# A change to a kernel

A Trainium2 kernel in raw Bass. Each change is traced through the code before it is run; then its result is given, and at the end why.

## The inputs

From the reference program:

~~~python
D_MODEL = 1024
BATCH = 1
SEQ = 2048
DEPTH = 1
DEC_BATCH = 8
DEC_SEQ = 8
PAST_LEN = 16384
PAGE_SIZE = 128
N_META = 16
HEAD_DIM = 64
ATT_HEADS = D_MODEL // HEAD_DIM
KV_HEADS = ATT_HEADS // 4
GQA_GROUP = ATT_HEADS // KV_HEADS
ATT_WIDTH = ATT_HEADS * HEAD_DIM
KV_WIDTH = KV_HEADS * HEAD_DIM
WINDOW = 128
ATT_SCALE = HEAD_DIM ** -0.5
ML_HEADS = 4
ML_WIDTH = D_MODEL
ML_DHEAD = ML_WIDTH // ML_HEADS
CHUNK = 128
ROPE_THETA = 10000.0
RMS_EPS = 1e-6
IN_WIDTHS = (ATT_WIDTH, KV_WIDTH, KV_WIDTH, ATT_WIDTH, ML_WIDTH, ML_WIDTH, ML_WIDTH, ML_WIDTH, ML_WIDTH, ML_HEADS, ML_HEADS, D_MODEL, D_MODEL)
N_IN = sum(IN_WIDTHS)
F_GATE_OFF = sum(IN_WIDTHS[:10])
kernel_name = "hybrid_swa_sink_mlstm_gated_merge_step"
_drawn_inputs = setup_inputs
def setup_inputs(seed: int = 0) -> dict:
    key = jax.random.key(seed)
    ks = jax.random.split(key, 20)
    f32 = jnp.float32
    x_prompt = jax.random.normal(ks[0], (BATCH, SEQ, D_MODEL), f32)
    x_sample = jax.random.normal(ks[1], (DEC_BATCH, DEC_SEQ, D_MODEL), f32)
    cache_win_k = jax.random.normal(ks[2], (DEPTH, DEC_BATCH, WINDOW, KV_HEADS, HEAD_DIM), f32)
    cache_win_v = jax.random.normal(ks[3], (DEPTH, DEC_BATCH, WINDOW, KV_HEADS, HEAD_DIM), f32)
    cache_meta_k = jax.random.normal(ks[4], (DEPTH, DEC_BATCH, N_META, KV_HEADS, HEAD_DIM), f32)
    cache_meta_v = jax.random.normal(ks[5], (DEPTH, DEC_BATCH, N_META, KV_HEADS, HEAD_DIM), f32)
    state_C = 0.05 * jax.random.normal(ks[6], (DEPTH, DEC_BATCH, ML_HEADS, ML_DHEAD, ML_DHEAD), f32)
    state_n = 0.1 * jnp.abs(jax.random.normal(ks[7], (DEPTH, DEC_BATCH, ML_HEADS, ML_DHEAD), f32))
    state_m = jax.random.normal(ks[8], (DEPTH, DEC_BATCH, ML_HEADS), f32)
    meta_tokens = jax.random.normal(ks[9], (N_META, D_MODEL), f32)
    g_pre = 1.0 + 0.05 * jax.random.normal(ks[10], (DEPTH, D_MODEL), f32)
    w_in = jax.random.normal(ks[11], (DEPTH, D_MODEL, N_IN), f32) * (D_MODEL ** -0.5)
    b_in = 0.02 * jax.random.normal(ks[12], (DEPTH, N_IN), f32)
    b_in = b_in.at[:, F_GATE_OFF:F_GATE_OFF + ML_HEADS].add(jnp.linspace(3.0, 6.0, ML_HEADS, dtype=f32))
    sinks = 0.5 * jax.random.normal(ks[13], (DEPTH, ATT_HEADS), f32)
    w_pa = jax.random.normal(ks[14], (DEPTH, ATT_WIDTH, D_MODEL), f32) * (ATT_WIDTH ** -0.5)
    w_pb = jax.random.normal(ks[15], (DEPTH, ML_WIDTH, D_MODEL), f32) * (ML_WIDTH ** -0.5)
    w_out = jax.random.normal(ks[16], (DEPTH, D_MODEL, D_MODEL), f32) * (D_MODEL ** -0.5)
    g_post = 1.0 + 0.05 * jax.random.normal(ks[17], (DEPTH, D_MODEL), f32)
    return {"x_prompt": x_prompt, "x_sample": x_sample,
            "cache_win_k": cache_win_k, "cache_win_v": cache_win_v,
            "cache_meta_k": cache_meta_k, "cache_meta_v": cache_meta_v,
            "state_C": state_C, "state_n": state_n, "state_m": state_m,
            "meta_tokens": meta_tokens, "g_pre": g_pre, "w_in": w_in, "b_in": b_in, "sinks": sinks,
            "w_pa": w_pa, "w_pb": w_pb, "w_out": w_out, "g_post": g_post}
def setup_inputs(seed=0):
    import zlib
    import numpy as np
    out = dict(_drawn_inputs(seed))
    spreads = {}
    factors = {'sinks': 8.0}
    for name, (base, spread) in spreads.items():
        noise = np.random.default_rng([zlib.crc32(name.encode()), seed]).standard_normal(out[name].shape)
        drawn = base * np.exp(spread * noise) if base else spread * noise
        out[name] = __import__('jax').numpy.asarray(drawn.astype(out[name].dtype))
    for name, factor in factors.items():
        out[name] = (out[name] * factor).astype(out[name].dtype)
    return out
~~~

## The kernel

This version passes the check below. Parts that the changes do not touch are left out, as marked.

~~~python
from contextlib import ExitStack
import numpy as np
import concourse.bass as bass
from concourse import mybir
F32 = mybir.dt.float32
F32R = mybir.dt.float32r
ACT = mybir.ActivationFunctionType
ALU = mybir.AluOpType
AX_X = mybir.AxisListType.X
P = 128
D = 1024
KT = D // P
# ... lines 13 to 22 left out
HD = 64
# ... lines 24 to 26 left out
MD = 256
# ... lines 28 to 37 left out
C_QM = C_ZA + HEADS * HD
C_KM = C_QM + D
C_VM = C_KM + D
C_OM = C_VM + D
C_ZM = C_OM + D
# ... lines 43 to 46 left out
W_COLS = 5 * MD
STG = 4
def mlstm_chunks(h):
    cols = [c + h * MD + j * P for c in (C_QM, C_KM, C_VM, C_OM, C_ZM) for j in range(MD // P)]
# ... lines 51 to 58 left out
def all_chunks():
    chunks, ml, at = [], [], []
# ... lines 61 to 69 left out
def const_arrays():
# ... lines 71 to 96 left out
    rows = [np.concatenate([mixed, no, no], 1), np.concatenate([meta, no, ok], 1),
# ... lines 98 to 113 left out
        for row in range(P):
# ... lines 115 to 143 left out
def load_chunk(eng, k, c):
# ... lines 145 to 149 left out
    slot = staged(k, c)
    done = k.stage_landed[stage_slot(k, c)]
    if m == "kv":
        for i, cc in enumerate((C_KA, C_VA)):
            src = k.w_in[:, cc + col * HD:cc + (col + 1) * HD].rearrange("(t p) n -> p t n", p=P)
# ... lines 155 to 179 left out
def prelude(nc, k):
    with ExitStack() as ctx:
# ... lines 182 to 185 left out
        def sem(name):
            return k.sem(name)
# ... lines 188 to 222 left out
        rows = sb("rows", [MH * NT, 2, P])
# ... lines 224 to 305 left out
        def _(act):
            def square(t, u, landed):
# ... lines 308 to 312 left out
                nc.scalar.activation(sd[:, u:u + 1], ss[:, u:u + 1], ACT.Sqrt, bias=eps[:, 0:1],
                                     scale=1.0 / D).then_inc(sd_done, 1)
# ... lines 315 to 321 left out
            def gate_rows(t, u):
# ... lines 323 to 325 left out
                nc.scalar.activation(ifrow[:, bass.ds(t, 1), :].rearrange("p a b -> p (a b)"),
                                     p_if[u][0:2 * MH, 0:P], ACT.Identity,
                                     bias=bif[:, 0:1]).then_inc(if_row, 1)
# ... lines 329 to 365 left out
        def _(dve):
            def scale(t, u):
# ... lines 368 to 389 left out
            count = [0]
# ... lines 391 to 501 left out
def load_h(eng, k, n, u, tile, landed_before):
# ... lines 503 to 505 left out
    src = k.h_t[tile] if isinstance(tile, int) else k.h_t[bass.ds(tile, 1)].rearrange("a p j n -> (a p) j n")
# ... lines 507 to 524 left out
def mlstm(nc, k):
    A, B, C = 0, 2 * MD, 4 * MD
    with ExitStack() as ctx:
# ... lines 528 to 531 left out
        def sem(name):
            return k.sem(name)
        bias = sb("ml_bias", [P, 2, W_COLS])
# ... lines 535 to 537 left out
        to = sb("ml_to", [P, MD])
# ... lines 539 to 541 left out
        rows = sb("ml_rows", [P, 2, 2, P])
# ... lines 543 to 565 left out
        tanh_ready, zo_ready, gate_ready = sem("tanh_ready"), sem("zo_ready"), sem("gate_ready")
# ... lines 567 to 575 left out
        c_out, n_tr, n_row = sem("c_out"), sem("n_tr"), sem("n_row")
# ... lines 577 to 582 left out
        def prepared(n):
            unit, part = (n - 1) // 3, (n - 1) % 3
# ... lines 585 to 601 left out
        def _(sp):
# ... lines 603 to 605 left out
            def load_rows(n, u):
                sp.wait_ge(wlog_ready, n - 1)
                src = k.rows_t[n:n + 1] if isinstance(n, int) else k.rows_t[bass.ds(n, 1)]
                sp.dma_start(rows[:, u], src.to_broadcast([P, 2, P])).then_inc(rows_in[u], 16)
            def load_prep(unit):
                s, kt = unit // KH, unit % KH
                for half in range(2):
                    src = k.weights[s][half * LW + kt * P:half * LW + (kt + 1) * P]
# ... lines 614 to 677 left out
        def _(act):
            for c in (8, 9):
                act_split_chunk(nc, k, c)
            def slot(h, t, n, u, half):
# ... lines 682 to 689 left out
                nc.scalar.activation(kw[:, :], qk[:, MD:2 * MD], ACT.Copy,
                                     scale=k.wl_col[:, h, bass.ds(t, 1)]).then_inc(kw_ready, 1)
                if isinstance(t, int) and t == 0:
# ... lines 693 to 695 left out
                    for b in range(NB):
                        nc.scalar.activation(kwz[:, b, :], kw[:, :], ACT.Copy,
                                             scale=k.seqcol[:, 0, b:b + 1]).then_inc(kwz_ready, 1)
# ... lines 699 to 768 left out
        def _(dve):
# ... lines 770 to 792 left out
            def slot(h, t, n, u, half):
# ... lines 794 to 832 left out
                if tile0:
                    if h >= 2:
                        dve.wait_ge(c_out, 16 * (h - 1))
# ... lines 836 to 885 left out
            def splits(h, t, part):
                for block_free, count, c in split_plan(h, t, part):
                    dve.wait_ge(block_free, count)
# ... lines 889 to 893 left out
        def _(pe):
# ... lines 895 to 898 left out
            def proj_ab(h, n, u, bank, col, width, done, free, nchunks):
# ... lines 900 to 905 left out
                project(nc, bank[:, 0:width], k.h_hi[:, u], k.h_lo[:, u], k, col, width).then_inc(done, 1)
# ... lines 907 to 1010 left out
def attention(nc, k):
    BASE = MH * NT
    QC, KC, VC, ZC = 0, GRP * HD, GRP * HD + HD, GRP * HD + 2 * HD
    NK = NMETA + 2 * P
    W = GRP * HD
    with ExitStack() as ctx:
# ... lines 1017 to 1020 left out
        def sem(name):
            return k.sem("at_" + name)
        bias = sb("bias", [P, 2, ZC + W])
# ... lines 1024 to 1089 left out
        waited, early_in = sem("waited"), sem("early_in")
# ... lines 1091 to 1100 left out
        def _(sp):
            def load_bias(a):
                for c, width, at in ((C_QA, W, QC), (C_KA, HD, KC), (C_VA, HD, VC), (C_ZA, W, ZC)):
                    src = k.b_in[0:1, c + a * width:c + (a + 1) * width]
                    sp.dma_start(bias[:, a % 2, at:at + width], src.to_broadcast([P, width])).then_inc(bias_in, 16)
# ... lines 1106 to 1115 left out
            for dst, src in ((kwin, k.cache_win_k), (vwin, k.cache_win_v)):
                sp.dma_start(dst[:, :, :], src[0].rearrange("b w h d -> w b (h d)")).then_inc(cache_in, 16)
            for dst, src in ((kmeta, k.cache_meta_k), (vmeta, k.cache_meta_v)):
                sp.dma_start(dst[:, :], src[0].rearrange("b w h d -> (b w) (h d)")).then_inc(cache_in, 16)
# ... lines 1120 to 1125 left out
            def slot(a, t, m, u, half):
# ... lines 1127 to 1139 left out
                if isinstance(t, int) and t == 0 and a + 1 == KVH:
                    sp.wait_ge(k.w_lo_ready, len(k.chunks))
                    sp.wait_ge(k.w_hi_ready, len(k.chunks))
# ... lines 1143 to 1154 stand in the diff
                        sp.dma_start(om[0, 0, :, a], kvo[0:NMETA, j]).then_inc(kv_out, 16)
                        for b in range(NB):
# ... lines 1157 to 1164 left out
            sp.wait_ge(yt_ready, last_m + 1)
            sp.dma_start(y_dram(KVH - 1, NPT), yt[:, last_m % 2]).then_inc(y_out[last_m % 2], 16)
# ... lines 1167 to 1173 stand in the diff
        def _(pool):
            nc.gpsimd.memset(vs[:, :, :], 0.0).then_inc(setup, 1)
# ... lines 1176 to 1204 left out
        def _(act):
            def slot(a, t, m, u, half):
# ... lines 1207 to 1217 left out
                nc.scalar.activation(zt[:, :], z[:, u], ACT.Tanh, scale=0.5).then_inc(zt_ready, 1)
# ... lines 1219 to 1226 left out
                if not is_first(m, 1):
# ... lines 1228 to 1230 left out
                    nc.scalar.activation(yt[:, 1 - u], p_b[:, W:2 * W].rearrange("p (j c) -> p j c", c=P),
                                         ACT.Copy, scale=0.5).then_inc(yt_ready, 1)
# ... lines 1233 to 1269 left out
            nc.scalar.activation(yt[:, last_m % 2], p_b[:, W:2 * W].rearrange("p (j c) -> p j c", c=P),
                                 ACT.Copy, scale=0.5).then_inc(yt_ready, 1)
        @block.vector
        def _(dve):
            V = nc.vector
            def evict_a(a, m):
# ... lines 1276 to 1279 left out
                V.tensor_tensor(qkv[:, :], p_a[:, 0:ZC], bias[:, a % 2, 0:ZC], ALU.add).then_inc(qkv_ready, 1)
# ... lines 1281 to 1291 left out
            def rotate(a, m, u):
# ... lines 1293 to 1298 left out
                V.tensor_tensor(qr[:, u, 0:n, 1, :], ra[:, :, 1, :], rb[:, :, 0, :], ALU.add).then_inc(rot_ready, 1)
                V.tensor_tensor(qr[:, u, n, 0, :], ra[:, GRP, 0, :], rb[:, GRP, 1, :], ALU.subtract)
                V.tensor_tensor(qr[:, u, n, 1, :], ra[:, GRP, 1, :], rb[:, GRP, 0, :], ALU.add).then_inc(rot_ready, 1)
# ... lines 1302 to 1307 left out
            def evict_z(a, m, u):
                dve.wait_ge(bias_in, 64 * (a + 1))
                dve.wait_ge(proj_b, m + 1)
                V.tensor_tensor(z[:, u], p_b[:, 0:W], bias[:, a % 2, ZC:ZC + W], ALU.add).then_inc(z_ready, 1)
# ... lines 1312 to 1323 left out
            def slot(a, t, m, u, half):
# ... lines 1325 to 1363 left out
                V.tensor_tensor(esl[:, :], nmx[:, :], sink[:, sk:sk + GRP], ALU.add).then_inc(den_step, 1)
# ... lines 1365 to 1371 left out
                V.tensor_tensor(den[:, :], rs[:, :], es[:, :], ALU.add).then_inc(den_step, 1)
# ... lines 1373 to 1403 left out
            def samples(a, m):
# ... lines 1405 to 1411 left out
                for i in range(2):
# ... lines 1413 to 1420 left out
                    V.tensor_tensor(sst[:, i, 3:4], sst[:, i, 1:2], sinks_s[:, 0, a:a + 1], ALU.add).then_inc(smp_dve, 1)
                for i in range(2):
                    dve.wait_ge(smp_act, c0 + 4 + 2 * i)
                    V.tensor_tensor(sst[:, i, 5:6], sst[:, i, 2:3], sst[:, i, 4:5], ALU.add).then_inc(smp_dve, 1)
# ... lines 1425 to 1436 left out
        def _(pe):
            T = nc.tensor
            def ready(a, m, u, free):
# ... lines 1440 to 1518 left out
            def samples(a, m, u):
# ... lines 1520 to 1532 left out
                for i in range(2):
                    rows = qts[:, 4 * i:4 * i + 4, :, :]
# ... lines 1535 to 1547 left out
                for i in range(2):
                    o = (p_t, p_o)[i]
                    cols = slice(i * HD, (i + 1) * HD)
# ... lines 1551 to 1568 left out
LW = 512
KH = KT // 2
NA = 4
N_PASS = 5
GA, PA, GB, PB, OUT = range(N_PASS)
N_ITEM = 1 + NPT // 2
N_PAIR_ITEMS = N_ITEM - 1
N_SINGLE, N_PAIR = 4, 7
N_PROD = N_SINGLE + N_PAIR * N_PAIR_ITEMS
Q_ALL = N_PASS * N_PROD
G_ALL = N_PASS * N_ITEM
# ... lines 1580 to 1585 stand in the diff
R11, R12, R21, R22 = range(4)
RAW_OF = {B11: R11, T1: R11, T2: R11, B21: R21, T3: R12, B22: R22, T4: R21}
SINGLE_SLOT = (T3, B22, B11, B21)
P1, P5, P6, P2, P7, P3, P4 = range(7)
STORING = (GA, PA, GB, OUT)
SCALING = (PA, PB, OUT)
GATING = (GA, GB)
def place(q):
    s, j = q // N_PROD, q % N_PROD
    i = min(j // N_PAIR, N_PAIR_ITEMS)
    return s, i, j - N_PAIR * i
def first_product(g):
    return g // N_ITEM * N_PROD + N_PAIR * (g % N_ITEM)
def is_single(g):
    return g % N_ITEM == N_PAIR_ITEMS
def begins(q):
# ... lines 1602 to 1604 left out
    return G_ALL if q == Q_ALL else None
# ... lines 1606 to 1609 left out
def tile_rows(g):
    return (0,) if is_single(g) else (2 * (g % N_ITEM) + 1, 2 * (g % N_ITEM) + 2)
def row_order(g, row):
    return 2 * (g % N_ITEM) + row
def row_uses(passes, g, row):
    s, i = g // N_ITEM, g % N_ITEM
    return (N_ITEM - row) * passes.index(s) + i + 1
def block_slots():
    at, spare = [list(range(N_PAIR))], [N_PAIR, N_PAIR + 1]
    for s in range(1, N_PASS):
        old = at[-1]
        at.append([old[FORMER[b]] if b in FORMER else spare[(B11, T1).index(b)] for b in range(N_PAIR)])
        spare = [old[B11], old[B21]]
    return at
SLOT_AT = block_slots()
def split_count(q):
    return q - sum(q > p for p in SPLIT_BEFORE)
def last_use(s, slot):
    if slot in SINGLE_SLOT:
        return first_product(N_ITEM * s + N_PAIR_ITEMS) + SINGLE_SLOT.index(slot) + 1
    return first_product(N_ITEM * s + N_PAIR_ITEMS - 1) + slot + 1
def freed_by(s, slot):
    if slot in FORMER:
        return last_use(s - 1, FORMER[slot])
# ... lines 1634 to 1652 stand in the diff
            return ctx.enter_context(nc.sbuf_tensor("tl_" + name, shape, dt))
        def pb(name):
            return ctx.enter_context(nc.psum_tensor("tl_bank_" + name, [P, 512], F32))
        def sem(name):
            return k.sem("tl_" + name)
        w_rest = sb("w", [P, 2, 2, KH, LW], F32R)
        raw = [k.h_raw, sb("raw", [P, 2, KT, P])]
        sums = sb("sums", [P, 4, KH, P])
        t1 = sb("t1", [P, LW])
        u2 = sb("u2", [P, LW])
        p5 = sb("p5", [P, LW])
        p7 = sb("p7", [P, LW])
        c = sb("c", [P, 2, D])
        e = sb("e", [P, 4, D])
        bias = sb("bias", [P, D + LW])
        small = sb("small", [P, 8])
        eps, ss, sd, rstd = small[:, 0:1], small[:, 1:3], small[:, 3:5], small[:, 5:7]
# ... lines 1670 to 1675 stand in the diff
        raw_in = [sem("raw_in0"), sem("raw_in1")]
        sums_ready, a_hi, a_lo, prod = sem("sums_ready"), sem("a_hi"), sem("a_lo"), sem("prod")
        t1_ready, u2_ready, u2b_ready = sem("t1_ready"), sem("u2_ready"), sem("u2b_ready")
        p5_ready, p7_ready, s5_ready = sem("p5_ready"), sem("p7_ready"), sem("s5_ready")
        c11_ready, c12_ready, c21_ready, c22_ready = sem("c11"), sem("c12"), sem("c21"), sem("c22")
        c_out = [sem("c_out0"), sem("c_out1")]
        e_in = [sem(f"e_in{i}") for i in range(4)]
        scaled = [sem("scaled0"), sem("scaled1")]
        tanh_ready = [sem("tanh0"), sem("tanh1")]
        merged = [sem("merged0"), sem("merged1")]
        mt_tr, mt_ready, mt_out = sem("mt_tr"), sem("mt_ready"), [sem("mt_out0"), sem("mt_out1")]
# ... lines 1687 to 1689 left out
        def raw_block(g, row, half):
            return raw[g % 2][:, row, half * KH:(half + 1) * KH, :]
        def raw_count(g):
            return 16 * (g // 2 + g % 2)
        def a_part(q, part):
            return k.a_all[:, part, RING[q % NA]]
        def w_row(at, part, t):
            if at < 2:
                return k.w_early[:, at, part, t, :]
            if at < 6:
                return k.w_all[:, at % 2, KH * part + t, (at // 2 - 1) * LW:(at // 2) * LW]
            if at == 6:
                return k.w_all[:, :, KH * part + t, 2 * LW:W_COLS]
            return w_rest[:, at - 7, part, t, :]
        def operand(g, j):
            if is_single(g):
# ... lines 1706 to 1708 left out
        def sum_count(g, j):
            if is_single(g):
                return sums_before(g) + 1 if j == 1 else None
# ... lines 1712 to 1720 stand in the diff
            if h // N_ITEM == OUT:
                eng.wait_ge(scaled[row], row_uses(SCALING, h, row))
            elif h // N_ITEM in STORING:
                eng.wait_ge(c_out[row], 16 * row_uses(STORING, h, row))
            else:
# ... lines 1726 to 1735 stand in the diff
                    sp.wait_ge(mt_out[0], 16 * (row_order(g, n - 1) + 1))
                    sp.wait_ge(mt_out[1], 16 * (row_order(g, n - 1) + 1))
                src = (k.h_t[t:t + n], k.y_t[t:t + n, :, 0:KT], k.h_t[t:t + n], k.y_t[t:t + n, :, KT:2 * KT],
                       k.m_t[t:t + n])[s]
                sp.dma_start(raw[g % 2][:, 0:n], src.rearrange("a p j n -> p a j n")).then_inc(raw_in[g % 2], 16)
            def load_bias(col):
                sp.dma_start(bias[:, 0:D], k.b_in[0:1, col:col + D].to_broadcast([P, D])).then_inc(bias_in, 16)
            def load_e(g, row):
                s, t, n = g // N_ITEM, tile_rows(g)[row], row_uses(SCALING, g, row)
                if s == OUT and g % N_ITEM:
                    sp.wait_ge(c_out[row], 16 * (row_uses(STORING, g, row) - 1))
                elif n > 1:
                    sp.wait_ge(scaled[row], n - 1)
                if s == OUT:
                    if t == 0:
                        sp.dma_start(e[S0:P, 0], k.x_sample.rearrange("b t d -> (b t) d")).then_inc(e_in[0], 16)
                    else:
                        sp.dma_start(e[:, row], k.x_prompt[0, (t - 1) * P:t * P]).then_inc(e_in[row], 16)
                else:
                    sp.wait_ge(c_out[row], 16 * row_uses(STORING, g - N_ITEM, row))
                    sp.dma_start(e[:, row], (k.ga_t if s == PA else k.gb_t)[t]).then_inc(e_in[row], 16)
# ... lines 1757 to 1768 stand in the diff
                        sp.dma_start(k.m_t[t, :, j * KH:(j + 1) * KH], mt[:, j * KH:(j + 1) * KH]).then_inc(mt_out[j], 16)
# ... lines 1770 to 1776 stand in the diff
                        sp.dma_start(k.o_y_p[0, (t - 1) * P:t * P], e[:, row]).then_inc(c_out[row], 16)
            def begun(q):
                g = begins(q)
                return g if g is not None and 0 < g < G_ALL else None
# ... lines 1781 to 1783 left out
            load_raw(1)
            load_bias(C_GA)
# ... lines 1786 to 1793 stand in the diff
                    load_raw(g + 1)
                if q == first_product(N_ITEM * PA + 1):
                    sp.wait_ge(c21_ready, N_PAIR_ITEMS)
                    sp.wait_ge(u2b_ready, N_PAIR_ITEMS)
# ... lines 1798 to 1800 left out
                if q == first_product(N_ITEM * OUT) + 2:
                    sp.wait_ge(merged[0], N_ITEM)
                    sp.dma_start(gpost, k.g_post.to_broadcast([P, D])).then_inc(gpost_in, 16)
# ... lines 1804 to 1811 stand in the diff
                g = ended(q - 1, 0)
# ... lines 1813 to 1819 stand in the diff
                    store(g, 1)
                g = begun(q - 2)
                if g is not None and not is_single(g) and (g // N_ITEM in (PA, PB) or g == N_ITEM * OUT):
                    load_e(g, 1)
                g = ended(q - 3, 0)
                if g is not None and g // N_ITEM == OUT:
                    store(g, 0)
                g = ended(q - 4, 0)
                if g is not None and g // N_ITEM == PB:
                    store(g, 0)
                g = begun(q - 4)
                if g is not None and g // N_ITEM == PB and not is_single(g):
                    load_pa(g, 1)
                g = begun(q - 5)
                if g is not None and g > N_ITEM * OUT:
                    load_e(g, 0)
                g = ended(q - 5, 1)
                if g is not None and g // N_ITEM == OUT:
                    store(g, 1)
                g = ended(q - 6, 1)
                if g is not None and g // N_ITEM == PB:
                    store(g, 1)
                g = begun(q - 7)
                if g is not None and g > N_ITEM * OUT and not is_single(g):
                    load_e(g, 1)
            sp.wait_ge(c_out[0], 16 * N_ITEM * len(STORING))
            sp.wait_ge(c_out[1], 16 * N_PAIR_ITEMS * len(STORING))
        @block.gpsimd
        def _(pool):
            G = nc.gpsimd
            def make_sums(g, which):
                n = sums_before(g)
                if g:
                    pool.wait_ge(raw_in[g % 2], raw_count(g))
                if is_single(g):
                    if which == 0:
                        pool.wait_ge(a_lo, split_count(first_product(g - 1) + P5 + 1))
                        G.tensor_tensor(sums[:, 0], raw_block(g, 0, 0), raw_block(g, 0, 1),
                                        ALU.add).then_inc(sums_ready, 1)
                    return
                before, pair_before = first_product(g - 1), g > 0 and not is_single(g - 1)
                if which == 0:
                    if g:
                        pool.wait_ge(a_lo, split_count(before + (P5 if pair_before else 1) + 1))
                    G.tensor_tensor(sums[:, 0], raw_block(g, 1, 0), raw_block(g, 1, 1),
                                    ALU.add).then_inc(sums_ready, 1)
# ... lines 1866 to 1880 left out
            def finish(g, row):
# ... lines 1882 to 1884 left out
                if s == PB:
                    pool.wait_ge(scaled[row], row_uses(SCALING, g, row))
                    pool.wait_ge(e_in[2 + row], 16 * row_uses((PB,), g, row))
                    G.tensor_tensor(c[:, row], c[:, row], e[:, 2 + row], ALU.add).then_inc(merged[row], 1)
                elif s == OUT:
                    pool.wait_ge(normed, row_order(g, row) + 1)
                    pool.wait_ge(e_in[row], 16 * row_uses(SCALING, g, row))
                    G.tensor_tensor(e[:, row], c[:, row], e[:, row], ALU.add).then_inc(scaled[row], 1)
            def make_db(n):
                pool.wait_ge(bias_in, 16 * n)
                G.tensor_tensor(db, bias[:, LW:D], bias[:, 0:LW], ALU.subtract).then_inc(db_ready, 1)
# ... lines 1896 to 1900 left out
            for g in range(G_ALL + 1):
# ... lines 1902 to 1913 left out
                if not is_single(g):
                    pool.wait_ge(u2_ready, m + 1)
                    if s in GATING:
                        G.tensor_tensor(t1[:, :], u2[:, :], db, ALU.add).then_inc(u2b_ready, 1)
                        pool.wait_ge(u2b_ready, m + 1 if s == GA else m + 1 - N_PAIR_ITEMS)
                    pool.wait_ge(p5_ready, m + 1)
                    G.tensor_tensor(p5[:, :], p5[:, :], t1[:, :] if s in GATING else u2[:, :],
                                    ALU.add).then_inc(s5_ready, 1)
                if not is_single(g):
# ... lines 1923 to 1925 left out
                    G.tensor_tensor(c[:, 1, LW:D], p5[:, :], p7[:, :], ALU.add).then_inc(c22_ready, 1)
        @block.scalar
        def _(act):
            A = nc.scalar
            def split_operand(q):
# ... lines 1931 to 1938 left out
                A.activation(a_part(q, 0), operand(g, j), ACT.Copy,
                             scale=-1.0 if negated(g, j) else 1.0).then_inc(a_hi, 1)
            def gate(g, row):
                if row == 0:
                    act.wait_ge(c11_ready, g + 1)
                    act.wait_ge(c12_ready, g + 1)
# ... lines 1945 to 1951 stand in the diff
                    act.wait_ge(c11_ready, g + 1)
                    act.wait_ge(c12_ready, g + 1)
# ... lines 1954 to 1956 left out
                if n == 1:
                    act.wait_ge(merged[1], N_PAIR_ITEMS)
# ... lines 1959 to 1963 left out
                A.activation(junk, c[:, row], ACT.Square, accum_out=ss[:, row:row + 1]).then_inc(ss_ready, 1)
# ... lines 1965 to 1967 left out
                A.activation(sd[:, row:row + 1], ss[:, row:row + 1], ACT.Sqrt, bias=eps,
                             scale=1.0 / D).then_inc(sd_ready, 1)
            def evict_mt(g, row):
                n = row_order(g, row)
                act.wait_ge(mt_tr, n + 1)
                if n == 0:
                    act.wait_ge(c21_ready, pairs_before(N_ITEM * PB))
                    act.wait_ge(c11_ready, N_ITEM * PB)
                    act.wait_ge(c12_ready, N_ITEM * PB)
                    act.wait_ge(u2b_ready, 2 * N_PAIR_ITEMS)
                for j in range(2):
                    if n:
                        act.wait_ge(mt_out[j], 16 * n)
                    A.activation(mt[:, j * KH:(j + 1) * KH, :], bank_t[j][:, :].rearrange("p (j n) -> p j n", n=P),
                                 ACT.Copy, scale=0.5).then_inc(mt_ready, 1)
            split_operand(1)
            split_operand(2)
            for q in range(Q_ALL + 6):
                if 0 < q <= Q_ALL:
# ... lines 1987 to 1992 left out
                    elif j == P1 and s not in GATING:
# ... lines 1994 to 1998 left out
                        A.activation(t1[:, :], bank_x[par][:, :], ACT.Copy).then_inc(t1_ready, 1)
                    elif j == P5:
# ... lines 2001 to 2003 left out
                        A.activation(p5[:, :], bank_z[par][:, :], ACT.Copy).then_inc(p5_ready, 1)
                    elif j == P7:
# ... lines 2006 to 2008 left out
                        A.activation(p7[:, :], bank_y[par][:, :], ACT.Copy).then_inc(p7_ready, 1)
# ... lines 2010 to 2025 left out
        def _(dve):
# ... lines 2027 to 2036 left out
            def scale_row(g, row, cols):
                dve.wait_ge(e_in[row], 16 * row_uses(SCALING, g, row))
                V.scalar_tensor_tensor(out=c[:, row, cols], in0=e[:, row, cols], scalar=1.0, in1=c[:, row, cols],
                                       op0=ALU.add, op1=ALU.mult).then_inc(scaled[row], 1)
            def evict_single(g, j):
                s, par = g // N_ITEM, g % 2
                bank = (bank_x if j == 3 else bank_z)[par]
                ready = c11_ready if j == 3 else c12_ready
                cols = slice(0, LW) if j == 3 else slice(LW, D)
# ... lines 2046 to 2057 stand in the diff
                        dve.wait_ge(c12_ready, g + 1)
                        dve.sem_inc(scaled[0], 1)
            def evict_pair(g, j):
                s, par, m = g // N_ITEM, g % 2, pairs_before(g)
                if j == P1 and s in GATING:
# ... lines 2063 to 2066 left out
                    dve.wait_ge(bias_in, 16 if s == GA else 32)
                    V.tensor_tensor(t1[:, :], bank_x[par][:, :], bias[:, 0:LW], ALU.add).then_inc(t1_ready, 1)
                elif j == P6:
# ... lines 2070 to 2074 left out
                    V.tensor_tensor(u2[:, :], bank_y[par][:, :], t1[:, :], ALU.add).then_inc(u2_ready, 1)
                elif j == P2:
                    c_free(dve, g, 0)
                    if s in GATING:
                        V.tensor_tensor(c[:, 0, 0:LW], bank_x[par][:, :], bias[:, 0:LW], ALU.add).then_inc(c11_ready, 1)
                    elif s == OUT:
                        V.tensor_copy(c[:, 0, 0:LW], bank_x[par][:, :]).then_inc(c11_ready, 1)
                    else:
                        dve.wait_ge(e_in[0], 16 * row_uses(SCALING, g, 0))
                        V.scalar_tensor_tensor(out=c[:, 0, 0:LW], in0=e[:, 0, 0:LW], scalar=1.0, in1=bank_x[par][:, :],
                                               op0=ALU.add, op1=ALU.mult).then_inc(c11_ready, 1)
                elif j == P3:
                    if s in GATING:
                        dve.wait_ge(u2b_ready, m + 1 if s == GA else m + 1 - N_PAIR_ITEMS)
                    V.tensor_tensor(c[:, 0, LW:D], bank_z[par][:, :], t1[:, :] if s in GATING else u2[:, :],
                                    ALU.add).then_inc(c12_ready, 1)
# ... lines 2091 to 2094 left out
                elif j == P4:
                    c_free(dve, g, 1)
                    V.tensor_tensor(c[:, 1, 0:LW], bank_y[par][:, :], u2[:, :], ALU.add).then_inc(c21_ready, 1)
# ... lines 2098 to 2132 left out
        def _(pe):
            T = nc.tensor
            def transposes(g, row):
                pe.wait_ge(merged[row], row_uses((PB,), g, row))
                if row_order(g, row):
                    pe.wait_ge(mt_ready, 2 * row_order(g, row))
                for j in range(KT):
                    last = T.transpose(bank_t[j // KH][:, (j % KH) * P:(j % KH + 1) * P], c[:, row, j * P:(j + 1) * P],
                                       k.ident[:, :])
                last.then_inc(mt_tr, 1)
            def bank_of(bank, at):
                return bank[:, :].rearrange("p (c n) -> p c n", c=2) if at == 6 else bank[:, :]
            def product(q):
                s, i, j = place(q)
                g = N_ITEM * s + i
                par, m = g % 2, pairs_before(g)
                slot = SINGLE_SLOT[j] if is_single(g) else j
# ... lines 2150 to 2155 stand in the diff
                    bank, fresh = (bank_z if j < 2 else bank_x)[par], j in (0, 2)
                    if j == 0:
# ... lines 2158 to 2160 left out
                else:
                    bank = {P1: bank_x, P2: bank_x, P5: bank_z, P3: bank_z, P6: bank_y, P7: bank_y, P4: bank_y}[j][par]
# ... lines 2163 to 2165 left out
                    elif j == P5 and g > 1:
# ... lines 2167 to 2191 left out
def hybrid_layer(nc, k):
    with ExitStack() as ctx:
        def sb(name, shape, dt=F32):
            return ctx.enter_context(nc.sbuf_tensor(name, shape, dt))
        def sem(name):
            return ctx.enter_context(nc.semaphore(name))
        k.sem = sem
        k.chunks, k.ML, k.AT = all_chunks()
        k.landed, slot_total = [], [0] * (2 * STG)
        for c, (m, _, _) in enumerate(k.chunks):
            slot_total[stage_slot(k, c)] += 32 if m == "kv" else 16
            k.landed.append(slot_total[stage_slot(k, c)])
        k.h_t = nc.dram_tensor("h_t", [NT, P, KT, P], F32).ap()
        k.y_t = nc.dram_tensor("y_t", [NT, P, 2 * KT, P], F32).ap()
        k.rows_t = nc.dram_tensor("rows_t", [MH * NT, 2, P], F32).ap()
        k.ga_t = nc.dram_tensor("ga_t", [NT, P, D], F32).ap()
# ... lines 2208 to 2213 stand in the diff
        with nc.sbuf_tensor("stage", [P, STG, KT, P], F32) as k.stage, nc.sbuf_tensor("prep_raw", [P, 4, LW], F32) as k.prep_raw:
            pass
        k.w_early = sb("w_early", [P, 2, 2, KH, LW], F32R)
        k.w_all = sb("w_all", [P, 2, KT, W_COLS], F32R)
        k.w_hi, k.w_lo = k.w_all[:, 0], k.w_all[:, 1]
        k.h_raw = sb("h_raw", [P, 2, KT, P])
        k.a_all = sb("a_all", [P, 2, NA, KH, P], F32R)
# ... lines 2221 to 2258 left out
    k.sem = mixer_sem
# ... lines 2260 to 2265 left out
    k.sem = stage_sem
# ... lines 2267 to 2282 left out
        self.w_in, self.w_pa, self.w_pb, self.w_out = ins["w_in"][0], ins["w_pa"][0], ins["w_pb"][0], ins["w_out"][0]
# ... lines 2284 to 2312 left out
~~~

## The check

Each version is built for the chip and then run in the instruction-level simulator with its race detector on. The run must end, and the outputs must be finite and agree with the reference within bounds. A version can fail by a data race, a semaphore race, a deadlock, NaN or inf, wrong values, a read of memory that it has not written, or a refusal by the build. The simulator fills memory that was never written with NaN and refuses most reads of bytes that still belong to an earlier tile.

## Change 1, to the kernel above

~~~diff
--- before.py
+++ after.py
@@ -1143,12 +1143,14 @@
                     sp.wait_ge(proj_a, m)
                     sp.wait_ge(proj_b, m)
                     for slot in range(4):
-                        load_block(sp, k, 0, slot, None, early_in)
+                        for part in range(2):
+                            load_block(sp, k, 0, slot, part, None, early_in)
                 if is_last(t) and a + 1 == KVH:
                     sp.wait_ge(proj_a, m + 1)
                     sp.wait_ge(proj_b, m + 1)
                     for slot in range(4, N_PAIR):
-                        load_block(sp, k, 0, slot, None, early_in)
+                        for part in range(2):
+                            load_block(sp, k, 0, slot, part, None, k.late_in)
                 if isinstance(t, int) and t == 0:
                     sp.wait_ge(kvo_ready, 4 * a + 2)
                     for j, (om, osm) in enumerate(((k.o_p_mk, k.o_s_wk), (k.o_p_mv, k.o_s_wv))):
@@ -1167,7 +1169,7 @@
             for s in y_out:
                 sp.wait_ge(s, 16 * (last_m + 1) // 2)
             sp.wait_ge(kv_out, 16 * KVH * (2 * NB + 4))
-            sp.wait_ge(early_in, 16 * (N_PAIR + 1))
+            sp.wait_ge(early_in, 32 * 4)
             sp.wait_ge(k.h_lo_ready, (MH + KVH) * NT + 1)
             sp.wait_ge(k.h_in[1], 16 * ((MH + KVH) * NT // 2 + 1))
         @block.gpsimd
@@ -1580,6 +1582,7 @@
 B11, T1, T2, B21, T3, B22, T4 = range(7)
 PREP = (B11, T1, B21, T3, B22, T2, T4)
 FORMER = {T2: T1, B21: T2, T3: T4, B22: T3, T4: B22}
+LOAD_AT = {T2: (-9, -8), B21: (-6, -4), T3: (-3, -2), B22: (-1, 0), T4: (2, 3)}
 N_SLOT = 9
 RING = (0, 2, 3, 1)
 SPLIT_BEFORE = (0, 3)
@@ -1634,19 +1637,22 @@
     return last_use(s - 2, (B11, B21)[(B11, T1).index(slot)]) if s > 1 else None
 def load_count(s, slot):
     at = SLOT_AT[s][slot]
-    return (32 if at == 6 else 16) * sum(SLOT_AT[r].count(at) for r in range(1, s + 1))
-def load_block(eng, k, s, slot, w_rest, landed):
+    return (64 if at == 6 else 32) * sum(SLOT_AT[r].count(at) for r in range(1, s + 1))
+def load_begins(s, slot, part):
+    if slot in FORMER:
+        return first_product(N_ITEM * s) + LOAD_AT[slot][part]
+    return first_product(N_ITEM * (s - 1) + 2) + 2 * (slot == T1) + part
+def load_block(eng, k, s, slot, part, w_rest, landed):
     at = SLOT_AT[s][slot]
-    src = k.w_split[s, slot]
+    src, rows = k.w_split[s, slot, :, part], slice(KH * part, KH * (part + 1))
     if at == 6:
-        for a in range(2):
-            eng.dma_start(k.w_all[:, a, :, 2 * LW:W_COLS].bitcast(F32),
-                          src[:, :, :, a * (LW // 2):(a + 1) * (LW // 2)].rearrange("p a t n -> p (a t) n")).then_inc(landed, 16)
+        for i in range(2):
+            eng.dma_start(k.w_all[:, i, rows, 2 * LW:W_COLS].bitcast(F32),
+                          src[:, :, i * (LW // 2):(i + 1) * (LW // 2)]).then_inc(landed, 16)
     elif 2 <= at < 6:
-        eng.dma_start(k.w_all[:, at % 2, :, (at // 2 - 1) * LW:(at // 2) * LW].bitcast(F32),
-                      src.rearrange("p a t n -> p (a t) n")).then_inc(landed, 16)
+        eng.dma_start(k.w_all[:, at % 2, rows, (at // 2 - 1) * LW:(at // 2) * LW].bitcast(F32), src).then_inc(landed, 16)
     else:
-        eng.dma_start((k.w_early[:, at] if at < 2 else w_rest[:, at - 7]).bitcast(F32), src).then_inc(landed, 16)
+        eng.dma_start((k.w_early[:, at, part] if at < 2 else w_rest[:, at - 7, part]).bitcast(F32), src).then_inc(landed, 16)
 def tail(nc, k):
     with ExitStack() as ctx:
         def sb(name, shape, dt=F32):
@@ -1670,6 +1676,7 @@
         db = bias[:, D:]
         mt = bias[:, 0:D].rearrange("p (j n) -> p j n", n=P)
         gpost, junk = e[:, 2], e[:, 3]
+        c_single = e[:, 2]
         bank_x, bank_y, bank_z = [pb("x0"), pb("x1")], [pb("y0"), pb("y1")], [pb("z0"), pb("z1")]
         bank_t = [pb("t0"), pb("t1")]
         w_in = [sem(f"w_in{i}") for i in range(N_SLOT)]
@@ -1712,9 +1719,17 @@
             return sums_before(g) + 1 + (P5, P6, P7, P3).index(j) if j in (P5, P6, P7, P3) else None
         def negated(g, j):
             return is_single(g) and j == 0
+        def c_row(g, row):
+            return c_single if is_single(g) and g // N_ITEM < PB else c[:, row]
         def row_before(g, row):
-            return g - 2 if row == 1 and is_single(g - 1) else g - 1
+            if row == 1 or g // N_ITEM <= PB:
+                return g - 2 if is_single(g - 1) else g - 1
+            return g - 1
         def c_free(eng, g, row):
+            if is_single(g) and g // N_ITEM < PB:
+                if g > N_ITEM:
+                    eng.wait_ge(c_out[row], 16 * row_uses(STORING, g - N_ITEM, row))
+                return
             h = row_before(g, row)
             if h < 0:
                 return
@@ -1726,10 +1741,10 @@
                 eng.wait_ge(mt_tr, row_order(h, row) + 1)
         @block.sync
         def _(sp):
-            def load_weights(s, slot):
+            def load_weights(s, slot, part):
                 if freed_by(s, slot) is not None:
                     sp.wait_ge(prod, freed_by(s, slot))
-                load_block(sp, k, s, slot, w_rest, w_in[SLOT_AT[s][slot]])
+                load_block(sp, k, s, slot, part, w_rest, w_in[SLOT_AT[s][slot]])
             def load_raw(g):
                 s, t, n = g // N_ITEM, tile_rows(g)[0], len(tile_rows(g))
                 if s == OUT:
@@ -1757,12 +1772,14 @@
             def load_pa(g, row):
                 if row_uses((PB,), g, row) > 1:
                     sp.wait_ge(merged[row], row_uses((PB,), g, row) - 1)
+                elif row == 0:
+                    sp.wait_ge(c_out[0], 16 * N_ITEM * (GB + 1))
                 sp.dma_start(e[:, 2 + row], k.pa_t[tile_rows(g)[row]]).then_inc(e_in[2 + row], 16)
             def store(g, row):
                 s, t = g // N_ITEM, tile_rows(g)[row]
                 if s in GATING:
                     sp.wait_ge(tanh_ready[row], row_uses(GATING, g, row))
-                    sp.dma_start((k.ga_t if s == GA else k.gb_t)[t], c[:, row]).then_inc(c_out[row], 16)
+                    sp.dma_start((k.ga_t if s == GA else k.gb_t)[t], c_row(g, row)).then_inc(c_out[row], 16)
                 elif s == PB:
                     for j in range(2):
                         sp.wait_ge(mt_ready, 2 * row_order(g, row) + j + 1)
@@ -1770,7 +1787,7 @@
                 else:
                     sp.wait_ge(scaled[row], row_uses(SCALING, g, row))
                     if s == PA:
-                        sp.dma_start(k.pa_t[t], c[:, row]).then_inc(c_out[row], 16)
+                        sp.dma_start(k.pa_t[t], c_row(g, row)).then_inc(c_out[row], 16)
                     elif t == 0:
                         sp.dma_start(k.o_y_s.rearrange("b t d -> (b t) d"), e[S0:P, row]).then_inc(c_out[row], 16)
                     else:
@@ -1786,8 +1803,9 @@
             for q in range(Q_ALL + 8):
                 for s in range(1, N_PASS):
                     for slot in range(N_PAIR):
-                        if q == (freed_by(s, slot) if slot in FORMER else first_product(N_ITEM * (s - 1) + 2)):
-                            load_weights(s, slot)
+                        for part in range(2):
+                            if q == load_begins(s, slot, part):
+                                load_weights(s, slot, part)
                 g = begun(q + 3)
                 if g is not None and g + 1 < G_ALL:
                     sp.wait_ge(a_lo, split_count(first_product(g)))
@@ -1804,8 +1822,6 @@
                 g = begun(q + 6)
                 if g is not None and g // N_ITEM in (PA, PB) and g % N_ITEM == 0:
                     load_e(g, 0)
-                    if g // N_ITEM == PB:
-                        load_pa(g, 0)
                 g = begun(q)
                 if g is not None and (g // N_ITEM in (PA, PB) and g % N_ITEM or g == N_ITEM * OUT):
                     load_e(g, 0)
@@ -1813,7 +1829,7 @@
                 if g is not None and g // N_ITEM in (GA, PA, GB):
                     store(g, 0)
                 g = begun(q - 2)
-                if g is not None and g // N_ITEM == PB and g % N_ITEM:
+                if g is not None and g // N_ITEM == PB:
                     load_pa(g, 0)
                 g = ended(q - 2, 1)
                 if g is not None and g // N_ITEM in (GA, PA, GB):
@@ -1945,7 +1961,7 @@
                 else:
                     act.wait_ge(c21_ready, pairs_before(g) + 1)
                     act.wait_ge(c22_ready, pairs_before(g) + 1)
-                A.activation(c[:, row], c[:, row], ACT.Tanh, scale=0.5).then_inc(tanh_ready[row], 1)
+                A.activation(c_row(g, row), c_row(g, row), ACT.Tanh, scale=0.5).then_inc(tanh_ready[row], 1)
             def mean_square(g, row):
                 n = row_order(g, row) + 1
                 if row == 0:
@@ -2046,12 +2062,12 @@
                 c_free(dve, g, 0)
                 if s in GATING:
                     dve.wait_ge(bias_in, 16 if s == GA else 32)
-                    V.tensor_tensor(c[:, 0, cols], bank[:, :], bias[:, cols], ALU.add).then_inc(ready, 1)
+                    V.tensor_tensor(c_row(g, 0)[:, cols], bank[:, :], bias[:, cols], ALU.add).then_inc(ready, 1)
                 elif s == OUT:
-                    V.tensor_copy(c[:, 0, cols], bank[:, :]).then_inc(ready, 1)
+                    V.tensor_copy(c_row(g, 0)[:, cols], bank[:, :]).then_inc(ready, 1)
                 else:
                     dve.wait_ge(e_in[0], 16 * row_uses(SCALING, g, 0))
-                    V.scalar_tensor_tensor(out=c[:, 0, cols], in0=e[:, 0, cols], scalar=1.0, in1=bank[:, :],
+                    V.scalar_tensor_tensor(out=c_row(g, 0)[:, cols], in0=e[:, 0, cols], scalar=1.0, in1=bank[:, :],
                                            op0=ALU.add, op1=ALU.mult).then_inc(ready, 1)
                     if j == 3:
                         dve.wait_ge(c11_ready, g + 1)
@@ -2150,6 +2166,8 @@
                 at = SLOT_AT[s][slot]
                 if i == 0 and s:
                     pe.wait_ge(w_in[at], load_count(s, slot))
+                if q in range(4, N_PAIR):
+                    pe.wait_ge(k.late_in, (32, 64, 128)[q - 4])
                 if q not in SPLIT_BEFORE:
                     pe.wait_ge(a_lo, split_count(q + 1))
                 if is_single(g):
@@ -2208,6 +2226,7 @@
         k.gb_t = nc.dram_tensor("gb_t", [NT, P, D], F32).ap()
         k.pa_t = nc.dram_tensor("pa_t", [NT, P, D], F32).ap()
         k.m_t = nc.dram_tensor("m_t", [NT, P, KT, P], F32).ap()
+        k.late_in = sem("late_in")
         k.w_split = nc.dram_tensor("w_split", [N_PASS, N_PAIR, P, 2, KH, LW], F32).ap()
         k.weights = (k.w_in[:, C_GA:C_GA + D], k.w_pa, k.w_in[:, C_GB:C_GB + D], k.w_pb, k.w_out)
         k.ident = sb("ident", [P, P])
~~~

### Trace

1. The diff, hunk by hunk.
- Attention SP: slots 0-3 load in two parts on `early_in`, slots 4-6 in two parts on the new `k.late_in`. The closing wait becomes `early_in` >= 128.
- `LOAD_AT`, `load_begins`, `load_count` (32, or 64 at place 6) and `load_block` with `part`.
- `c_single = e[:, 2]`, `c_row`, `row_before`, `c_free`.
- `load_weights` by part. `load_pa` waits on `c_out[0]` and moves later for the first PB item. `store`, tanh and `evict_single` use `c_row`.
- PE waits on `k.late_in` at products 4, 5, 6. `late_in` is declared.

2. Constants: NPT = 16, so `N_PAIR_ITEMS` = 8, `N_ITEM` = 9, `N_PROD` = 4 + 56 = 60, `Q_ALL` = 300, `G_ALL` = 45. PB is 3, so `c_single` serves the singles of GA, PA and GB: g = 8, 17, 26.

3. Are the shapes of `load_block` right? `k.w_split[s, slot, :, part]` is [P, 4, 512]. `k.w_all[:, at % 2, rows, ...]` is [P, 4, 512], and `k.w_early[:, at, part]` is [P, 4, 512]. Place 6 takes two DMAs of [P, 4, 256] per part into `w_all[:, i, rows, 1024:1280]`. `w_row` reads `k.w_all[:, :, KH * part + t, 2 * LW:W_COLS]`, which is the same layout. SBUF partitions stay in dim 0. The shapes agree.

4. Are the pass-to-pass loads safe? For T2 at pass s, `freed_by` is `last_use(s-1, T1)` = 60s - 9, and the parts start at 60s - 9 and 60s - 8. B21 is freed at 60s - 8 and starts at -6, -4. T3 is freed at -4 and starts at -3, -2. B22 is freed at -3 and starts at -1, 0. T4 is freed at -2 and starts at 2, 3, and product 60s + 6 needs it. B11 and T1 start at 60(s-1) + 14 to 17, past their release at 60(s-1) - 1 and 60(s-1). Each load into a place used before keeps `sp.wait_ge(prod, freed_by(s, slot))`, so no overwrite precedes a last read.

5. Can `w_in` counts be met wrongly? Each place has its own semaphore. A block posts 32 (64 at place 6), and `load_count` asks for the full cumulative total. The next block in the same place is issued only after `prod` shows that the earlier one was used. For example place 6 is loaded at s = 1 (T3), 2 (B22), 3 (T4), 4 (T3), with waits of 64, 128, 192, 256. Closed by one block in flight per place.

6. `early_in`: slots 0-3, two DMAs each, is 8 x 16 = 128, and the wait is `32 * 4`. It waits for everything posted, so completion order does not matter.

7. `late_in`: slot 4 posts 2 x 16 = 32, slot 5 posts 32 more, slot 6 posts 4 x 16 = 64. The total is 128. The issuing loop is
`for slot in range(4, N_PAIR): for part in range(2): load_block(sp, k, 0, slot, part, None, k.late_in)`
with no wait inside. All eight DMAs are therefore in flight together on one semaphore.

8. Who waits? `pe.wait_ge(k.late_in, (32, 64, 128)[q - 4])`. At q = 4 the value 32 is meant to say that slot 4's two DMAs landed. Does anything order those two before slot 5 and slot 6? The closing waits printed for attention name `y_out`, `kv_out`, `early_in`, `h_lo_ready` and `h_in[1]`, never `late_in`. The old text had the seven blocks (eight DMAs) under `early_in` >= 16 * 8, a full total; that wait has gone for slots 4-6.

9. The Trainium skill's page on DMA bandwidth and descriptors says completion is not FIFO per issuing engine, and that when DMAs in flight share a semaphore, early completions of the later one can fill the count of the earlier one. Unless an earlier wait shows the loads landed, 32 can be made of increments from slot 4 part 0 and slot 5 part 0 while slot 4 part 1 is still moving. The same would then hold for 64 at q = 5. Only 128 at q = 6 is sound by itself. PE at q = 4 reads `k.w_all[:, 0, ..., 512:1024]`, the bytes of slot 4, so the count guards real data. Followed to a possible failure of the semaphore kind.

10. Might another wait order PE against it? Products 4 and 5 also wait on `a_lo`, which counts operand splits, and at s = 0 the `w_in` wait is skipped by `if i == 0 and s`. Neither concerns the weights. Some product lines are left out, but taken by itself the added wait has two meanings.

11. `c_single` before GA: e[:, 2] is first written at g = 8 by `evict_single`. At g = 17 `c_free` waits for `c_out[0]` >= 16 * `row_uses(STORING, 8, 0)` = 16 * 9, and at g = 26 for 16 * 18. These are the stores of the previous singles, so reuse of e[:, 2] is guarded.

12. Does `load_pa` overwrite it too early? Its first row 0 call waits for `c_out[0]` >= 16 * 27, all row 0 stores of GA, PA and GB. It runs at q = 182 by `begun(q - 2)`. `ended` is partly left out, but the GB store call `ended(q - 1, 0)` precedes it in the loop for products finished at 180. No cycle shows. `gpost` in e[:, 2] waits for `merged[0]` >= `N_ITEM`, after the last use in PB.

13. `row_before` for row 0 at g = 9 gives h = 7, and the wait is `c_out[0]` >= 16 * 8 = 128. c[:, 0] was last stored by g = 7, the 8th store. The single's store at g = 8 is the 9th on the same semaphore. Is the 8th known complete before the 9th is issued? Previously the single's `c_free` waited for it. Now g = 8 returns without a wait, and `store(8, 0)` waits only for `tanh_ready`. Two row 0 stores can be in flight, and 112 + 16 can be mixed from both. The same arises at g = 18 (16 * 17) and g = 27 (16 * 26). This is a second wait of the same kind, met later.

14. Are the old partial waits like this? `load_e(9, 0)` waits for `c_out[0]` >= 16, but later pair stores follow DVE waits on earlier ones, so that count is unambiguous. `e_in`, `raw_in`, `mt_out` and `y_out` are split by row, half or parity. The mLSTM `c_out` wait of 16 * (h - 1) might be similar, yet its issuing lines are left out.

15. Operand legality: `c_row(g, 0)[:, cols]` is [P, 512] in SBUF, with one PSUM input beside an SBUF input on VectorE. Tanh in place on e[:, 2] is the same form as on c. Both are legal.

16. Weighing. The weight timetable, counts and shapes close. The `late_in` thresholds 32 and 64 come first, at the fourth and fifth indices of the tail's products, and would be ambiguous if nothing shows the loads landed before the tail. The `c_out[0]` waits follow at g = 9. The forecast is a semaphore race; the remaining doubt is whether the detector treats DMAs of one queue as completing in order.

Verdict before the run: it fails with a semaphore race (chance of passing: 35 in 100).

### Result

The version failed with a semaphore race.

~~~text
SemaphoreRace: DVE (I-17572) waits for semaphore $141 tl_c_out0 >= 128, which can be met by SP (I-14235) (incremented it to 128) and also by SP (I-14246) (incremented it to 144): on hardware the wait may pass after either.
~~~

## Trying a fix

Step 13: the DVE wait `tl_c_out0` >= 128 can meet SP's increment to 128 or to 144. Each store must follow its row's previous store, covering the 144 threshold too. Steps 8 and 9 are not named by the message: in case `late_in` 32 and 64 have the same slip, PE takes the full 128.

~~~diff
--- before.py
+++ after.py
@@ -1778,4 +1778,6 @@
             def store(g, row):
                 s, t = g // N_ITEM, tile_rows(g)[row]
+                if s in STORING and row_uses(STORING, g, row) > 1:
+                    sp.wait_ge(c_out[row], 16 * (row_uses(STORING, g, row) - 1))
                 if s in GATING:
                     sp.wait_ge(tanh_ready[row], row_uses(GATING, g, row))
@@ -2167,6 +2169,6 @@
                 if i == 0 and s:
                     pe.wait_ge(w_in[at], load_count(s, slot))
-                if q in range(4, N_PAIR):
-                    pe.wait_ge(k.late_in, (32, 64, 128)[q - 4])
+                if q == 4:
+                    pe.wait_ge(k.late_in, 128)
                 if q not in SPLIT_BEFORE:
                     pe.wait_ge(a_lo, split_count(q + 1))
~~~

Every `c_out` increment now follows those before it, so 128, 144, 272 and 416 have one meaning each. SP waits only for DMAs already issued, which closes no cycle. PE takes the full `late_in` total before product 4, and products 5 and 6 follow in its queue. The remaining risk is a hidden fault in the moved weight loads or in `e[:, 2]`, with several supporting lines left out; a pass is more likely than not. Chance of passing: 80 in 100.

The patched version passed the check.

The run confirms that ordering the `c_out` stores closes the reported race; the patched version was not run on a chip. The patch cures the fault. The new wait in `store` is wider than the fault: row 1 stores were already held, by `c_free` in GA, PA, GB and PB and by the `c_out` wait of `load_e` in OUT. SP now waits before each later store, and product 4 gives up its staged start. The run does not show that the check needed the `late_in` hunk.

## Why change 1 failed

By the Trainium skill's page on DMA bandwidth and descriptors, engines finish independently, so a later DMA on a shared semaphore can fill an earlier count. Before the change, item 8 used `c[:, 0]`, and its own `c_free` waited for store 7 before anything led to `store(8, 0)`. With the change `c_free` returns without a wait at g = 8, so stores 7 and 8 can be in flight together on `c_out[0]`. A chip could be harmed (not run): item 9 may overwrite `c[:, 0]` while store 7 still reads it for `ga_t`.

The trace in hindsight. The forecast was right, but it ranked another cause first. Step 13 found the reported fault with the right numbers.

Step 16 is false in "The `late_in` thresholds 32 and 64 come first", taken as what the check would name: the report names `tl_c_out0`, though products 4 and 5 precede item 9. No report names `late_in`, and the patched version changed those waits, so its pass cannot tell whether the check would have.

The result settles, for `c_out[0]`, that two SP stores are not taken as completing in order.

To carry over. When a change gives one item its own buffer and drops its wait for the previous store, check whether its own store still increments the semaphore on which a later writer waits for that earlier store.
